# A change to a kernel

A Trainium2 kernel in Tile. Each change is traced through the code before it is run; then its result is given, and at the end why.

## The inputs

From the reference program:

~~~python
D_MODEL = 1024
BATCH = 1
SEQ = 1024
DEPTH = 2
GRID_W = 64
CTX_LEN = 256
N_HEADS_A = 4
DH_A = 64
DV_A = 2 * DH_A
WIDTH_A = N_HEADS_A * DV_A
N_HEADS_B = 4
DK_B = 64
DV_B = 64
WIDTH_BK = N_HEADS_B * DK_B
WIDTH_B = N_HEADS_B * DV_B
FN_GROUPS = 4
FN_GROUP_DIM = 64
WIDTH_C = FN_GROUPS * FN_GROUP_DIM
MIX_WIDTH = WIDTH_A + WIDTH_B + WIDTH_C
PROJ_SIZES = (WIDTH_A, WIDTH_A, WIDTH_A, WIDTH_BK, WIDTH_BK, WIDTH_BK, WIDTH_B, WIDTH_B, WIDTH_C)
PROJ_WIDTH = 3 * WIDTH_A + 3 * WIDTH_BK + 2 * WIDTH_B + WIDTH_C
D_FF = 2816
CONV_W = 3
Q_BLOCK = 128
CHUNK = 64
ROPE_BASE = 10000.0
EPS = 1e-6
kernel_name = 'hybrid_diffattn_hgrn2_fnet_convffn_dit'
_drawn_inputs = setup_inputs
def setup_inputs(seed: int = 0) -> dict:
    key = jax.random.key(seed)
    ks = jax.random.split(key, 20)
    f32 = jnp.float32
    def nrm(k, shape, s):
        return s * jax.random.normal(k, shape, f32)
    return {
        'x': nrm(ks[0], (BATCH, SEQ, D_MODEL), 1.0),
        'c': nrm(ks[1], (BATCH, D_MODEL), 1.0),
        'ctx': nrm(ks[2], (BATCH, CTX_LEN, D_MODEL), 1.0),
        'c_ctx': nrm(ks[3], (D_MODEL,), 1.0),
        'w_ada': nrm(ks[4], (DEPTH, D_MODEL, 6 * D_MODEL), 0.5 * D_MODEL ** -0.5),
        'b_ada': nrm(ks[5], (DEPTH, 6 * D_MODEL), 0.02),
        'norm1_w': 1.0 + nrm(ks[6], (DEPTH, D_MODEL), 0.05),
        'norm2_w': 1.0 + nrm(ks[7], (DEPTH, D_MODEL), 0.05),
        'w_in': nrm(ks[8], (DEPTH, D_MODEL, PROJ_WIDTH), D_MODEL ** -0.5),
        'lam_qk': nrm(ks[9], (DEPTH, 4, DH_A), 0.1),
        'subln_w': 1.0 + nrm(ks[10], (DEPTH, DV_A), 0.05),
        'lb_param': nrm(ks[11], (DEPTH, 2, WIDTH_BK), 0.5),
        'hgrn_norm_w': 1.0 + nrm(ks[12], (DEPTH, DV_B), 0.05),
        'w_fnet': nrm(ks[13], (DEPTH, WIDTH_C, WIDTH_C), WIDTH_C ** -0.5),
        'w_out': nrm(ks[14], (DEPTH, MIX_WIDTH, D_MODEL), MIX_WIDTH ** -0.5),
        'w_up': nrm(ks[15], (DEPTH, D_MODEL, 2 * D_FF), D_MODEL ** -0.5),
        'conv_w': jnp.array([0.0, 1.0, 0.0], f32)[None, :, None] + nrm(ks[16], (DEPTH, CONV_W, 2 * D_FF), 0.2),
        'conv_b': nrm(ks[17], (DEPTH, 2 * D_FF), 0.02),
        'w_down': nrm(ks[18], (DEPTH, D_FF, D_MODEL), D_FF ** -0.5),
        'final_norm_w': 1.0 + nrm(ks[19], (D_MODEL,), 0.05),
    }
def setup_inputs(seed=0):
    import zlib
    import numpy as np
    out = dict(_drawn_inputs(seed))
    spreads = {}
    factors = {'norm1_w': 2.907,
     'lam_qk': 8.0,
     'subln_w': 4.249,
     'hgrn_norm_w': 8.0,
     'conv_b': 6.539,
     'norm2_w': 4.65}
    for name, (base, spread) in spreads.items():
        noise = np.random.default_rng([zlib.crc32(name.encode()), seed]).standard_normal(out[name].shape)
        drawn = base * np.exp(spread * noise) if base else spread * noise
        out[name] = __import__('jax').numpy.asarray(drawn.astype(out[name].dtype))
    for name, factor in factors.items():
        out[name] = (out[name] * factor).astype(out[name].dtype)
    return out
~~~

## The kernel

This version passes the check below. Parts that the changes do not touch are left out, as marked.

~~~python
import math
from contextlib import ExitStack
import concourse.bass as bass
import concourse.tile as tile
from concourse import mybir
from concourse._compat import with_exitstack
F32 = mybir.dt.float32
BF16 = mybir.dt.bfloat16
F32R = mybir.dt.float32r
AF = mybir.ActivationFunctionType
ALU = mybir.AluOpType
AX = mybir.AxisListType
PSUM = bass.MemoryType.PSUM
P = 128
D = 1024
KD = D // P
CTX = 256
LAT = 1024
T = CTX + LAT
DEPTH = 2
# ... lines 21 to 29 left out
NF = DFF // P
EPS = 1e-6
LAT_CH = [(256, 512), (768, 512)]
CTX_CH = [(0, 256)]
# ... lines 34 to 57 left out
def backbone(ctx: ExitStack, tc: tile.TileContext, xt, cvec, wada, wada0, win, winv, wout, wup, wdown, wfn,
             small, lam4, cst, rope, dft, chm, out, dbg=None):
    nc = tc.nc
    V, S, G, PE, DMA = nc.vector, nc.scalar, nc.gpsimd, nc.tensor, nc.sync
    cp = ctx.enter_context(tc.tile_pool(name="const", bufs=1))
    wp = ctx.enter_context(tc.tile_pool(name="w", bufs=3))
    dp = ctx.enter_context(tc.tile_pool(name="dram", bufs=1, space=bass.MemoryType.DRAM))
    cs = cp.tile([P, NCST], F32, name="cs")
    sm = cp.tile([P, NSM], F32, name="sm")
    DMA.dma_start(out=sm, in_=small)
    DMA.dma_start(out=cs, in_=cst)
# ... lines 69 to 82 left out
    xmd = [dp.tile([KD, P, T], F32, name=f"xmd{l}") for l in range(DEPTH)]
    actd = [dp.tile([NF, P, T], F32, name=f"actd{l}") for l in range(DEPTH)]
    csd = dp.tile([2, D], F32, name="csd")
    mod = [[cp.tile([P, 48], F32, name=f"mod{l}_{s}") for s in range(2)] for l in range(DEPTH)]
# ... lines 87 to 93 left out
    def modcol(l, s, part, k):
        return mod[l][s][:, part * 8 + k: part * 8 + k + 1]
    def load_w(src, n=1024):
        raw = wp.tile([P, 1024], F32, tag="wr", bufs=2, name="wr")
        DMA.dma_start(out=raw[:, :n], in_=src)
        hi = wp.tile([P, 1024], F32R, tag="wh", name="wh")
        S.copy(out=hi[:, :n], in_=raw[:, :n])
        lo = wp.tile([P, 1024], F32R, tag="wl", bufs=2, name="wl")
        G.tensor_tensor(out=lo[:, :n], in0=raw[:, :n], in1=hi[:, :n], op=ALU.subtract)
        return hi, lo
    def terms3(kw):
        first, second = [], []
        for w, c, h in kw:
# ... lines 107 to 123 stand in the diff
        for s in range(2):
            t = pool.tile([P, D], F32, tag=f"cb{s}", bufs=1, name="cb")
            DMA.dma_start(out=t, in_=cvec[s].partition_broadcast(P))
            silus.append(S.activation(out=t, in_=t, func=AF.Silu))
            DMA.dma_start(out=csd[s:s + 1], in_=t[0:1])
            cb.append(t)
        ct = pool.tile([P, KD, 2], F32, tag="ct", bufs=1, name="ct")
        silus.append(S.activation(out=ct, in_=sm[:, SM["c"]:SM["c"] + 16].rearrange("p (k s) -> p k s", s=2), func=AF.Silu))
# ... lines 132 to 136 left out
        ws, raws = [], []
        for i in range(4):
# ... lines 139 to 143 left out
            for j in range(2):
                raw = places[2 + j]
# ... lines 146 to 148 left out
        for i in range(4):
            n0 = i * 2
            for j in range(2):
                raw, n = raws[i * 2 + j], 8 + n0 + j
# ... lines 153 to 189 left out
        n0, n1 = tiles[0], tiles[-1] + 1
        for si in s:
# ... lines 192 to 196 left out
    def ada_halves(pool, l, conds, tiles):
        part = pool.tile([P, 2, 4, len(tiles)], F32, tag="part", name="part")
        for q in range(4):
            cb = pool.tile([P, 2, 256], F32, tag="kts", bufs=2, name="cq")
            for si in conds:
                DMA.dma_start(out=cb[:, si, :], in_=csd[si, q * 256:(q + 1) * 256].partition_broadcast(P))
            for i in range(0, len(tiles), 2):
                raw = pool.tile([P, 2, 256], F32, tag="kts", bufs=2, name="adaq")
                DMA.dma_start(out=raw, in_=wada[l, tiles[i]:tiles[i] + 2, :, q * 256:(q + 1) * 256].rearrange("i p k -> p i k"))
                for j in range(2):
                    for si in conds:
                        junk = pool.tile([P, NLEV, CH], F32, tag="mk", bufs=2, name="adaj")[:, 0:4, :]
                        V.scalar_tensor_tensor(out=junk.rearrange("p l t -> p (l t)"), in0=raw[:, j, :], scalar=1.0, in1=cb[:, si, :], op0=ALU.mult, op1=ALU.mult,
                                               accum_out=part[:, si, q, i + j:i + j + 1])
                yield
        n0, n1 = tiles[0], tiles[-1] + 1
        for si in conds:
            m = mod[l][si][:, n0:n1]
            V.tensor_tensor(out=m, in0=part[:, si, 0], in1=part[:, si, 1], op=ALU.add)
            for q in (2, 3):
                V.tensor_tensor(out=m, in0=m, in1=part[:, si, q], op=ALU.add)
            mod_bias(l, si, n0, n1)
# ... lines 219 to 224 left out
        V.tensor_tensor(out=mod[l][s][:, n0:n1], in0=mod[l][s][:, n0:n1], in1=sm[:, o + n0:o + n1], op=ALU.add)
    def mod_scale(l, s, which, k0=0, k1=KD):
        o = SM["n1" if which == 0 else "n2", l]
        part = 1 if which == 0 else 4
        V.scalar_tensor_tensor(out=scl[l][s][:, which * 8 + k0:which * 8 + k1], in0=mod[l][s][:, part * 8 + k0:part * 8 + k1],
                               scalar=1.0, in1=sm[:, o + k0:o + k1], op0=ALU.add, op1=ALU.mult)
    def ranges(with_ctx):
        return [(256, 1024, 0)] + ([(0, 256, 1)] if with_ctx else [])
    class Rstd:
        def __init__(self, acc, tmp):
            self.acc, self.tmp, self.seen, self.more = acc, tmp, set(), {}
        def add(self, x, t0, n, eng=None):
            r = slice(t0, t0 + n)
            if t0 in self.seen:
                sq = self.tmp(n)
                S.activation(out=sq[:, :n], in_=x[:, r], func=AF.Square)
                if eng is PE:
                    self.more.setdefault(t0, []).append(sq)
                    return
                (eng or V).tensor_tensor(out=self.acc[:, r], in0=self.acc[:, r], in1=sq[:, :n], op=ALU.add)
            else:
                self.seen.add(t0)
                S.activation(out=self.acc[:, r], in_=x[:, r], func=AF.Square)
        def finish(self, ps, t0, n):
            r = self.acc[:, t0:t0 + n]
            parts = [r] + self.more.get(t0, [])
            for i, a in enumerate(parts):
                PE.matmul(ps[:, :n], lhsT=ones, rhs=a[:, :n], start=(i == 0), stop=(i == len(parts) - 1))
            S.activation(out=r, in_=ps[:, :n], func=AF.Ln, scale=1.0 / D, bias=eps_t)
            S.activation(out=r, in_=r, func=AF.Exp, scale=-0.5)
    def four(name, side):
        es = ExitStack()
# ... lines 257 to 263 stand in the diff
                hh, hl = hs[k]
                t = tmp()[:, :n]
# ... lines 266 to 272 stand in the diff
                    S.activation(out=t, in_=t, func=AF.Identity, bias=bias)
                    S.copy(out=hh[:, r], in_=t)
                    G.tensor_tensor(out=hl[:, r], in0=t, in1=hh[:, r], op=ALU.subtract)
    def spill(ep, dst):
        def f(ps, t0, n):
            st = ep.tile([P, 512], F32, tag="st", name="st")
            S.copy(out=st[:, :n], in_=ps)
# ... lines 280 to 286 left out
    def opening(l, hs, ep, pops, ws, steps):
        nts = OPEN
        acc, done = {}, {}
        for ks, chunks in steps:
            for t0, n in chunks:
                for k in ks:
                    for (nt, isq), w in zip(nts, ws):
# ... lines 294 to 296 left out
                        if key not in acc:
                            acc[key], done[key] = pops[t0 >= CTX].tile([P, 512], F32, tag="o", name="o"), 0
                        for a, b in terms3([(w, k * P, hs[k])]):
                            PE.matmul(acc[key][:, :n], lhsT=a, rhs=b[:, t0:t0 + n], start=(done[key] == 0), stop=(done[key] == 3 * KD - 1))
                            done[key] += 1
                for nt, isq in nts:
                    if done.get((nt, t0)) == 3 * KD:
                        spill(ep, pj[l][0, isq])(acc[nt, t0][:, :n], t0, n)
    def mixers(l, hs, hpool, epool, ep, hside, oside):
        last = l == DEPTH - 1
# ... lines 307 to 322 stand in the diff
                    for k in range(4):
                        for wi, hi in ((0, 0), (0, 1), (1, 0)):
                            terms.append((wi, hs[i * 4 + k][hi], w[wi][:, k * 256:(k + 1) * 256]))
                terms.sort(key=lambda x: x[0])
                for i in range(0, T // P, 2):
                    ps = psg.tile([P, 2, 256], F32, tag="g", name="gv")
                    for z in range(2):
                        for m, (_, a, b) in enumerate(terms):
                            PE.matmul(ps[:, z, :], lhsT=a[:, (i + z) * P:(i + z + 1) * P], rhs=b, start=(m == 0), stop=(m == len(terms) - 1))
# ... lines 332 to 346 stand in the diff
                    for i in range(2):
                        gemm(WT[22 + i], qch, spill(ep, ud[l][i]), ada)
                    mark("hgrn1")
                    hgrn_pair(l, 1, gp, psx, gemm, gemm_v, both, qch)
                    mark("fill1")
                    gemm_v(0, ada)
                    head(2, ada)
                    for _ in ada:
                        pass
                zpools = [tc.tile_pool(name=f"za{l}", bufs=1, side=oside)]
# ... lines 357 to 366 left out
                def late(h):
# ... lines 368 to 372 left out
                    for isq in range(2):
                        for t0, n in ([] if isq and last else CTX_CH) + [(CTX + a, W) for a in range(0, LAT, W)]:
                            cs_ = slice(t0, t0 + n)
                            raw = rpp.tile([P, W], F32, tag="raw", bufs=nb, name="raw")
# ... lines 377 to 401 left out
                with tc.tile_pool(name=f"fnet{l}", bufs=1, side=oside) as fp:
# ... lines 403 to 411 left out
        zpools.append(tc.tile_pool(name=f"zb{l}", bufs=1, side=oside))
# ... lines 413 to 418 left out
        with tc.tile_pool(name=f"att{l}", bufs=2, side=hside) as ap, tc.tile_pool(name=f"psa{l}", bufs=2, space=PSUM) as pst, \
                tc.tile_pool(name=f"psb{l}", bufs=2, space=PSUM) as ptt, \
                tc.tile_pool(name=f"ropes{l}", bufs=1, side=hside) as rp:
            rps.append(rp)
            mark("att")
            early, over = attention(l, ap, zs, lambda h: zs.append(late(h)), pst, ptt)
# ... lines 425 to 427 left out
        with tc.issue_after(early.ins):
            ms = [load_merge(l, k, mtile(pool, tag), last) for k, pool, tag in places]
# ... lines 430 to 432 left out
        G.tensor_scalar(out=mp[:, 0, :n], in0=x[:, :n], scalar1=1.0, scalar2=None, op0=ALU.mult)
        G.tensor_tensor(out=mp[:, 1, :n], in0=x[:, :n], in1=mp[:, 0, :n], op=ALU.subtract)
        DMA.dma_start(out=mgd[l][k, :, :, t0:t0 + n].rearrange("i p t -> p i t"), in_=mp[:, :, :n].bitcast(F32))
    def merge_scaled(l, k, t0, n, ps, scale, pool, tag, bufs):
        mp = pool.tile([P, 2, 512], F32R, tag=tag, bufs=bufs, name="mp")
        S.activation(out=mp[:, 0, :n], in_=ps[:, :n], func=AF.Copy, scale=scale)
        V.scalar_tensor_tensor(out=mp[:, 1, :n], in0=ps[:, :n], scalar=scale, in1=mp[:, 0, :n], op0=ALU.mult, op1=ALU.subtract)
        DMA.dma_start(out=mgd[l][k, :, :, t0:t0 + n].rearrange("i p t -> p i t"), in_=mp[:, :, :n].bitcast(F32))
    def load_merge(l, k, m, last):
        for t0, n in LAT_CH + ([] if last else CTX_CH) if k == NH - 1 else [(CTX, LAT) if last else (0, T)]:
            DMA.dma_start(out=m[:, :, t0:t0 + n].bitcast(F32), in_=mgd[l][k, :, :, t0:t0 + n].rearrange("i p t -> p i t"))
        return k, (m[:, 0, :], m[:, 1, :])
# ... lines 445 to 483 stand in the diff
        S.activation(out=w[:, :n], in_=w[:, :n], func=AF.Exp, scale=-1.0)
        S.activation(out=w[:, :n], in_=w[:, :n], func=AF.Ln, bias=one_t)
        g = gp.tile([P, 512], F32, tag="g", bufs=2, name="g")
        V.scalar_tensor_tensor(out=g[:, :n], in0=ps, scalar=0.0, in1=w[:, :n], op0=ALU.min, op1=ALU.subtract)
# ... lines 488 to 490 left out
    def hgrn_pair(l, p, gp, psx, gemm, gemm_v, both, qch):
        last = l == DEPTH - 1
        NCK = T // CH
# ... lines 494 to 498 left out
        ds = gp.tile([P, 2, NCK, CH], F32, tag="ds", name="ds")
# ... lines 500 to 536 left out
        for t0, n in segs(both):
# ... lines 538 to 566 left out
        S.activation(out=dec, in_=tb, func=AF.Exp)
# ... lines 568 to 573 left out
        before = [{orders[d][i]: orders[d][i - 1] for i in range(1, NCK)} for d in range(2)]
        for t0, n in segs(qch):
# ... lines 576 to 592 left out
                    E = gp.tile([P, 2, SG], F32, tag="E", bufs=2, name="E")
# ... lines 594 to 661 left out
        DMA.dma_start(out=wf, in_=wfn[l])
        cm = fp.tile([P, 2, 2, P], F32, name="cm")
        DMA.dma_start(out=cm, in_=chm)
        for t0, L, s in ranges(with_ctx):
# ... lines 666 to 695 left out
                u2 = fp.tile([P, 3], F32, tag="u2", bufs=2, name="u2")
# ... lines 697 to 730 left out
        last = l == DEPTH - 1
        q0 = 256 if last else 0
        def prep(h):
            if len(zs) == h:
                more(h)
            zk, zq, zl = zs[h]
            vt = ap.tile([P, T // P, P], F32, tag="vt", name="vt")
            anchor[h] = DMA.dma_start(out=vt, in_=vd[l][h // 2, :, h % 2 * P:(h % 2 + 1) * P].rearrange("(g p) v -> p g v", p=P))
            oh = ap.tile([P, 10, P], F32, tag="oh", name="oh")
            st = ap.tile([P, 4, 10], F32, tag="st", name="st")
            heads[h] = {"zk": zk, "zq": zq, "zl": zl, "vt": vt, "oh": oh, "st": st}
# ... lines 742 to 800 left out
                w["at"] = ap.tile([P, 10, P], F32, tag="at", name="at")
# ... lines 802 to 808 left out
        def product(i):
            h, qs = work[i]
            w, hd = keep[i], heads[h]
            m, a = len(qs), qs[0]
            op = ptt.tile([P, 2, P], F32, tag="t", name="op")
            nb = w["nk"] // P
            for k in range(m):
                for j in range(nb):
                    heads["mm"] = PE.matmul(op[:, k, :], lhsT=w["at"][:, k * nb + j, :], rhs=hd["vt"][:, j, :], start=(j == 0), stop=(j == nb - 1))
            V.tensor_copy(out=hd["oh"][:, a:a + m, :], in_=op[:, :m, :])
            for qt in qs:
                jk = ap.tile([P, P], F32, tag="jk", name="jk")
                S.activation(out=jk, in_=hd["oh"][:, qt, :], func=AF.Square, accum_out=hd["st"][:, 2, qt:qt + 1])
# ... lines 822 to 858 left out
    class Blocks:
# ... lines 860 to 864 left out
        def room(self, pool):
            xt = [pool.tile([P, 512], F32R, tag=f"xt{i}", name="xt") for i in range(16)]
            hs = self.hs
# ... lines 868 to 870 left out
        def scaled(self, k, r, s):
            x = self.xs[k][:, r]
            V.scalar_tensor_tensor(out=x, in0=x, scalar=scl[self.l][s][:, 8 + k:9 + k], in1=self.rs[:, r], op0=ALU.mult, op1=ALU.mult)
            return x
        def parts(self, x, bias, hi, lo):
            S.activation(out=hi, in_=x, func=AF.Identity, bias=bias)
            V.scalar_tensor_tensor(out=lo, in0=x, scalar=bias, in1=hi, op0=ALU.add, op1=ALU.subtract)
        def add(self, chunk):
            t0, n = chunk
            l, xs, r = self.l, self.xs, slice(t0, t0 + n)
# ... lines 881 to 892 stand in the diff
            b2 = self.b2 = [modcol(l, 0, 3, 4 + k) for k in range(4)]
            b11, b12, b22 = ([xs[i + k][:, h] for k in range(4)] for i, h in ((0, H0), (0, H1), (4, H1)))
# ... lines 895 to 905 stand in the diff
                self.split(V, b11[k], self.T2[k])
            for k in range(4):
                V.scalar_tensor_tensor(out=b12[k], in0=b22[k], scalar=self.db[:, k:k + 1], in1=b12[k], op0=ALU.add, op1=ALU.subtract)
# ... lines 909 to 918 stand in the diff
            eng.tensor_tensor(out=to[1], in0=x, in1=to[0], op=ALU.subtract)
        def fourth(self, pool):
# ... lines 921 to 947 stand in the diff
                try:
                    rest.send(after.ins)
                except StopIteration:
                    pass
        turn_w = [0]
        def split(x, r=slice(0, 1024)):
            turn_w[0] += 1
            h = wp.tile([P, 1024], F32R, tag="wh", name="wh")
            w = nrm.tile([P, 1024], F32R, tag="wl2", bufs=1, name="wl") if turn_w[0] % 3 == 0 else wp.tile([P, 1024], F32R, tag="wl", bufs=2, name="wl")
            S.copy(out=h[:, r], in_=x[:, r])
            V.tensor_tensor(out=w[:, r], in0=x[:, r], in1=h[:, r], op=ALU.subtract)
            return h, w
        def bank(name):
            return psp.tile([P, 512], F32, tag="s", name=name)
        def product(ps, w, c, ops, first):
            todo = [(w[i], k, ops[k][j]) for i, k, j in [(0, k, j) for k in range(4) for j in range(2)] + [(1, k, 0) for k in range(4)]]
            for i, (a, k, b) in enumerate(todo):
                PE.matmul(ps, lhsT=a[:, c + k * P:c + (k + 1) * P], rhs=b, start=(first and i == 0), stop=(i == len(todo) - 1), skip_group_check=True)
        def context(w):
            if last:
                return None
            ps = pcp.tile([P, 256], F32, tag="gc", bufs=2, name="gc")
            for h in range(2):
                product(ps, w, h * 512, [tuple(x[:, 0:256] for x in hs[h * 4 + k]) for k in range(4)], h == 0)
            return ps
        class Job:
            pass
        def load(j):
            j.r2 = nrm.tile([P, 1024], F32, tag="wr2", bufs=2 if last else 1, name="wr2")
# ... lines 977 to 989 stand in the diff
            product(j.A, j.w1, 512, blocks.B21, True)
            j.c1 = context(j.w1)
        def sums(j):
            a11, a12, a21, a22 = j.r1[:, q1], j.r1[:, q2], j.r2[:, q1], j.r2[:, q2]
            V.tensor_tensor(out=q[:, q2], in0=a21, in1=a22, op=ALU.add)
            V.tensor_tensor(out=q[:, q1], in0=q[:, q2], in1=a11, op=ALU.subtract)
# ... lines 996 to 1001 stand in the diff
            j.B = bank("pB")
            def p6():
                product(j.E, w, 0, blocks.T2, False)
                S.copy(out=u1[:, q2], in_=j.E)
            def p5():
                product(j.B, w, 512, blocks.T1, True)
                S.copy(out=u2[:, q2], in_=j.B)
            for x in (p5, p6) if j.f == 0 else (p6, p5):
                x()
        def third(j):
            w = split(j.r1)
            product(j.E, w, 0, blocks.T3, False)
# ... lines 1014 to 1030 stand in the diff
            return cvs[turn_cv[0] % len(cvs)]
        def conv(nt, u, c):
            cv = nextcv()
            tap = [sm[:, cw + nt * 3 + j:cw + nt * 3 + j + 1] for j in range(3)]
            for src, t0, n in ([] if last else [(c, 0, 256)]) + [(u, 256, 1024)]:
                S.activation(out=cv[:, t0:t0 + n], in_=src, func=AF.Identity, scale=tap[1], bias=sm[:, cb + nt:cb + nt + 1])
                V.scalar_tensor_tensor(out=cv[:, t0 + 1:t0 + n], in0=src[:, 0:n - 1], scalar=tap[0], in1=cv[:, t0 + 1:t0 + n], op0=ALU.mult, op1=ALU.add)
                done = V.scalar_tensor_tensor(out=cv[:, t0:t0 + n - 1], in0=src[:, 1:n], scalar=tap[2], in1=cv[:, t0:t0 + n - 1], op0=ALU.mult, op1=ALU.add)
            return cv, done
        def gate(j):
            j.g, done = conv(j.f, u1, j.c1)
            fill(done, 1)
        def close(j):
            v, done = conv(NF + j.f, u2, j.c2)
            fill(done, 1)
            silu = S.activation(out=j.g[:, lo:], in_=j.g[:, lo:], func=AF.Silu)
            if j.f == NF - 1:
                with tc.issue_after(silu.ins):
                    S.preload_act_table_set("natural_log_exp_and_others")
            G.tensor_tensor(out=v[:, lo:], in0=j.g[:, lo:], in1=v[:, lo:], op=ALU.mult)
            DMA.dma_start(out=actd[l][j.f, :, lo:], in_=v[:, lo:])
# ... lines 1052 to 1069 stand in the diff
                fourth(before)
            if not ahead:
# ... lines 1072 to 1090 stand in the diff
        def fill(after, n):
            for _ in range(n):
                try:
                    rest.send(after.ins)
                except StopIteration:
                    pass
        def down(fs):
            ws = [(load_w(wdown[l, f]), a) for f, a in fs]
            for d in range(KD):
                terms = terms3([(w, d * P, act) for w, act in ws])
                for t0, n in LAT_CH + ([] if last else CTX_CH):
                    r = slice(t0, t0 + n)
                    ps = psp.tile([P, 512], F32, tag="s", name="gl") if t0 else pcp.tile([P, 256], F32, tag="gc", bufs=2, name="gc")
                    for j, (a, b) in enumerate(terms):
                        PE.matmul(ps[:, :n], lhsT=a, rhs=b[:, r], start=(j == 0), stop=(j == len(terms) - 1))
                    done = V.scalar_tensor_tensor(out=xs[d][:, r], in0=ps[:, :n], scalar=modcol(l, 0 if t0 else 1, 5, d), in1=xs[d][:, r],
                                                  op0=ALU.mult, op1=ALU.add)
                fill(done, d % 2)
        def down_last(fs, norm):
            ws = [(load_w(wdown[l, f]), a) for f, a in fs]
            before = None
            chunks = LAT_CH[:1] + [(768, 256), (1024, 256)] if last else LAT_CH + CTX_CH
            for ci, (t0, n) in enumerate(chunks):
                r = slice(t0, t0 + n)
                step = 4 if ci == 0 else 1
                for d0 in range(0, KD, step):
# ... lines 1117 to 1122 left out
                    for d in dd:
                        V.scalar_tensor_tensor(out=xs[d][:, r], in0=pss[d], scalar=modcol(l, 0 if t0 else 1, 5, d), in1=xs[d][:, r],
                                               op0=ALU.mult, op1=ALU.add)
                        norm.add(xs[d], t0, n, G if ci < 2 and d % 2 == 0 else PE if t0 == 1024 and d > 3 else V)
                        if before and d == (3 if n == 512 else 6):
                            norm.finish(psp.tile([P, 512], F32, tag="s", name="ss"), *before)
                before = (t0, n)
            return before
# ... lines 1131 to 1150 stand in the diff
    prepool = tc.tile_pool(name="pre0", bufs=1, side="right")
    pre = prepool.__enter__()
    n1 = tc.tile_pool(name="n1", bufs=1, side="right")
    np_ = n1.__enter__()
    wpool, wps = four("wa", "left")
    pspool, pops, ps0 = open_psum(0)
    mark("norm1_0")
    norm = Rstd(np_.tile([P, T], F32, tag="acc", name="acc"), lambda n: np_.tile([P, 512], F32, tag="sq", bufs=3, name="sq"))
    def ntmp():
# ... lines 1160 to 1166 left out
    def finish_x(t0, n):
        norm.finish(ps0.tile([P, 512], F32, tag="a", bufs=2, name="ss"), t0, n)
# ... lines 1169 to 1184 left out
    hs = htiles(hps)
    epool = tc.tile_pool(name="stage0", bufs=2, side="left")
    ep = epool.__enter__()
    def steps0():
        there = {LAT_CH[0]: 0}
        for k in range(0, KD, 2):
# ... lines 1191 to 1197 stand in the diff
            if late:
                mark("norm1_0")
                norm_x(*late)
                finish_x(*late)
                there[late] = 0
    opening(0, hs, ep, pops, ws0, steps0())
    if True:
        lq = ntmp().rearrange("p (l i d) -> p l i d", l=DEPTH, d=DH)
        DMA.dma_start(out=lq, in_=lam4)
        lt = ntmp()[:, :256].rearrange("p (l i d) -> p l i d", l=DEPTH, d=DH)
        V.tensor_tensor(out=lt, in0=lq[:, :, 0:4:2, :], in1=lq[:, :, 1:4:2, :], op=ALU.mult)
        ls = pre.tile([P, DEPTH, 2], F32, tag="ls", name="ls")
        V.tensor_reduce(out=ls, in_=lt, axis=AX.X, op=ALU.add)
# ... lines 1211 to 1221 left out
        V.tensor_tensor(out=lw[:, 0, :], in0=x0, in1=x1, op=ALU.max)
        V.tensor_tensor(out=lw[:, 1, :], in0=x0, in1=lw[:, 0, :], op=ALU.subtract)
        V.tensor_tensor(out=lw[:, 2, :], in0=x1, in1=lw[:, 0, :], op=ALU.subtract)
# ... lines 1225 to 1229 left out
        V.tensor_tensor(out=lx[:, 0, :], in0=lx[:, 1, :], in1=lx[:, 2, :], op=ALU.add)
        S.activation(out=lx[:, 0, :], in_=lx[:, 0, :], func=AF.Ln)
        V.tensor_tensor(out=lbt[:, 0, :], in0=lw[:, 2, :], in1=lx[:, 0, :], op=ALU.subtract)
        V.tensor_tensor(out=lbt[:, 1, :], in0=lw[:, 1, :], in1=lx[:, 0, :], op=ALU.subtract)
        V.tensor_tensor(out=lbt[:, 2, :], in0=x0, in1=x1, op=ALU.subtract)
    for p_ in (n1, pspool, prepool, xpool):
        p_.__exit__(None, None, None)
# ... lines 1237 to 1246 stand in the diff
                    mod_scale(l, s, 1)
            n0 = n1
            yield
    def ada_rest(pool):
        cqs = [pool.tile([P, 256], F32, tag=f"cq{i}", name="cq") for i in range(2)]
        raws = [pool.tile([P, 256], F32, tag=f"adaq{i}", name="adaq") for i in range(2)]
        yield from ada_quarters(pool, 0, (0, 1), range(40, 48), cqs, raws)
# ... lines 1254 to 1263 left out
        t = pool.tile([P, LAT if latents else T], F32, tag=tag, name="xs")
# ... lines 1265 to 1267 left out
    for l in range(DEPTH):
        last = l == DEPTH - 1
        src = [xt[k] for k in range(KD)] if l == 0 else [xsd[k] for k in range(KD)]
        hside, oside = ("left", "right")[::1 - 2 * (l % 2)]
        ms, mpools, over = mixers(l, hs, hpool, epool, ep, hside, oside)
        held = []
        def pool(name, side, bufs=1):
            held.append(tc.tile_pool(name=f"{name}{l}", bufs=bufs, side=side))
# ... lines 1276 to 1278 left out
        nrm = pool("nrm", hside)
        base = len(held)
        pspool = tc.tile_pool(name=f"psbc{l}", bufs=8 if last else 6, space=PSUM)
        psp = pspool.__enter__()
        pcpool = tc.tile_pool(name=f"psc{l}", bufs=2, space=PSUM)
        pcp = pcpool.__enter__() if not last else None
        acc = nrm.tile([P, T], F32, name="acc")
        q = nrm.tile([P, 1024], F32, name="q")
        p1 = nrm.tile([P, 512], F32, name="p1")
        squares = {n: [t[:, a:a + n] for t, w in ((q, 1024), (p1, 512)) for a in range(0, w, n)] for n in (256, 512)}
        def norm_of():
            def tmp(n):
                squares[n].append(squares[n].pop(0))
                return squares[n][-1]
            return Rstd(acc, tmp)
        norm = norm_of()
        hs = [m for _, m in ms]
        place = tc.tile_pool(name=f"xt{l}", bufs=1, side=hside)
        xb, xa = (tc.tile_pool(name=f"x{n}{l}", bufs=1, side=oside) for n in "ba")
        xbp, xap = xb.__enter__(), xa.__enter__()
        xs = [columns((xap if k < 4 else xbp), f"x{k}", last) for k in range(KD)]
# ... lines 1300 to 1309 stand in the diff
            blocks.add(chunk)
            mark("wout")
        xa.__exit__(None, None, None)
        fourth = tc.tile_pool(name=f"t4{l}", bufs=1, side=hside)
        blocks.fourth(fourth.__enter__())
        xb.__exit__(None, None, None)
        fpool = tc.tile_pool(name=f"ffn{l}", bufs=1, side=oside)
        fp = fpool.__enter__()
# ... lines 1318 to 1324 stand in the diff
        xs = [columns(xp, f"x{k}", last) for k in range(KD)]
        late, norm = phase_down(l, xs, hs, psp, pcp, cvs, norm_of, acts, rest)
        rs = norm.acc
        for p_ in (fpool, *mpools):
            p_.__exit__(None, None, None)
        tp_ = pool("tmp", hside)
        def ftmp():
            return tp_.tile([P, T], F32, tag="t", bufs=3, name="t")
        if not last:
            pcpool.__exit__(None, None, None)
            pspool.__exit__(None, None, None)
            mark("norm1_1")
            for k in range(KD):
                DMA.dma_start(out=xsd[k][:, CTX:], in_=xs[k][:, CTX:])
            hpool, hps = four(f"h{l + 1}", oside)
# ... lines 1340 to 1353 stand in the diff
            opening(l + 1, hs, ep, pops, [load_w(win[l + 1, nt]) for nt, _ in OPEN], steps())
        else:
            mark("final")
            norm.finish(psp.tile([P, 512], F32, tag="s", name="ss"), *late)
            for t0, n in LAT_CH[:1] + [(768, 256), (1024, 256)]:
                for k in range(KD):
                    x = xs[k][:, t0:t0 + n]
# ... lines 1361 to 1401 left out
    for si, L in enumerate((LAT, CTX)):
# ... lines 1403 to 1410 left out
    for si, L in enumerate((LAT, CTX)):
# ... lines 1412 to 1471 left out
~~~

## The check

Each version is built for the chip and then run in the instruction-level simulator with its race detector on. The run must end, and the outputs must be finite and agree with the reference within bounds. A version can fail by a data race, a semaphore race, a deadlock, NaN or inf, wrong values, a read of memory that it has not written, or a refusal by the build. The simulator fills memory that was never written with NaN and refuses most reads of bytes that still belong to an earlier tile. Tile gives a tile its slot at its first write; tiles of one tag take their slots in the order in which the code first writes them, while other ready work may be reordered; a deadlock over slots is found when the kernel is built.

## Change 1, to the kernel above

~~~diff
--- before.py
+++ after.py
@@ -107,17 +107,12 @@
             first += [(w[0][:, c:c + P], h[0]), (w[0][:, c:c + P], h[1])]
             second.append((w[1][:, c:c + P], h[0]))
         return first + second
-    def ada_tiles(fp, l, s, tiles, cb, eng_of, junks):
+    def ada_tiles(fp, l, s, tiles, cb, junk):
         for n in tiles:
             raw = fp.tile([P, D], F32, tag="adaw", bufs=3, name="adaw")
             DMA.dma_start(out=raw, in_=wada[l, n])
             for si in s:
-                acc = mod[l][si][:, n:n + 1]
-                if eng_of() is V:
-                    V.scalar_tensor_tensor(out=junks[0], in0=raw, scalar=1.0, in1=cb[si], op0=ALU.mult, op1=ALU.mult, accum_out=acc)
-                else:
-                    G.tensor_tensor(out=junks[1], in0=raw, in1=cb[si], op=ALU.mult)
-                    S.activation(out=junks[1], in_=junks[1], func=AF.Copy, accum_out=acc)
+                V.scalar_tensor_tensor(out=junk, in0=raw, scalar=1.0, in1=cb[si], op0=ALU.mult, op1=ALU.mult, accum_out=mod[l][si][:, n:n + 1])
     silus = []
     def ada_start(pool, psp, wpools):
         cb = []
@@ -257,7 +252,7 @@
         return es, [es.enter_context(tc.tile_pool(name=f"{name}{i}", bufs=1, side=side)) for i in range(4)]
     def htiles(hps):
         return [tuple(hps[k // 2].tile([P, T], F32R, tag=f"{t}{k}", name=t) for t in ("hh", "hl")) for k in range(KD)]
-    def modulated(xs, rs, l, which, chunks, tmp, hs, ks=range(KD), even=0):
+    def modulated(xs, rs, l, which, chunks, tmp, hs, ks=range(KD), on_v=(0,)):
         for t0, n in chunks:
             s, r = 0 if t0 else 1, slice(t0, t0 + n)
             for k in ks:
@@ -266,7 +261,7 @@
                 bias = modcol(l, s, 0 if which == 0 else 3, k)
                 V.scalar_tensor_tensor(out=t, in0=xs[k][:, r], scalar=scl[l][s][:, which * 8 + k:which * 8 + k + 1], in1=rs[:, r],
                                        op0=ALU.mult, op1=ALU.mult)
-                if k % 2 == even:
+                if k % 2 in on_v:
                     S.activation(out=hh[:, r], in_=t, func=AF.Identity, bias=bias)
                     V.scalar_tensor_tensor(out=hl[:, r], in0=t, scalar=bias, in1=hh[:, r], op0=ALU.add, op1=ALU.subtract)
                 else:
@@ -307,16 +302,16 @@
         both = LAT_CH + CTX_CH
         qch = LAT_CH if last else both
         with tc.tile_pool(name=f"psx{l}", bufs=3, space=PSUM) as psx, tc.tile_pool(name=f"psg{l}", bufs=3, space=PSUM) as psg:
-            def gemm(nt, chunks, evac, also=()):
+            def gemm(nt, chunks, evac, also=iter(())):
                 w = load_w(win[l, nt])
                 for t0, n in chunks:
                     ps = psg.tile([P, 512], F32, tag="g", name="g")
                     for i, (a, b) in enumerate(terms3([(w, k * P, hs[k]) for k in range(KD)])):
                         PE.matmul(ps[:, :n], lhsT=a, rhs=b[:, t0:t0 + n], start=(i == 0), stop=(i == 3 * KD - 1))
                     evac(ps[:, :n], t0, n)
-                    for _ in also:
-                        break
-            def gemm_v(j, also=()):
+                    for _ in range(l + 1):
+                        next(also, None)
+            def gemm_v(j, also=iter(())):
                 ws = [load_w(winv[l, j, i]) for i in range(2)]
                 terms = []
                 for i, w in enumerate(ws):
@@ -332,15 +327,15 @@
                     st = ep.tile([P, 2, 256], F32, tag="st", name="st")
                     S.copy(out=st, in_=ps)
                     DMA.dma_start(out=vd[l][j, i * P:(i + 2) * P, :].rearrange("(g p) v -> p g v", p=P), in_=st)
-                    for _ in also:
-                        break
-            def head(h, also=()):
+                    for _ in range(l + 1):
+                        next(also, None)
+            def head(h, also=iter(())):
                 gemm(4 + h, both, spill(ep, pj[l][h, 0]), also)
                 gemm(h, qch, spill(ep, pj[l][h, 1]), also)
             if True:
                 with tc.tile_pool(name=f"hgrn{l}", bufs=1, side=oside) as gp:
                     mark("hgrn0")
-                    ada = ada_halves(gp, l, (0, 1) if l == 0 else (0,), range(16, 24))
+                    ada = ada_halves(gp, l, (0, 1), range(16, 24)) if l == 0 else ada_halves(gp, l, (0,), range(16, 32))
                     hgrn_pair(l, 0, gp, psx, gemm, gemm_v, both, qch)
                     mark("fill0")
                     head(1, ada)
@@ -445,39 +440,47 @@
     def wout_all(l, xs, ms, psp, pcp, xsrc, norm, ada, over, before_last):
         last = l == DEPTH - 1
         lo = 256 if last else 0
-        late = None
-        for ds in [[0, 1]] + [[d] for d in range(2, KD - 2)] + [[KD - 2, KD - 1]]:
-            ws = []
-            for d in ds:
-                DMA.dma_start(out=xs[d][:, lo:], in_=xsrc[d][:, lo:])
-                ws.append(load_w(wout[l, d]))
-            end = ds[-1] == KD - 1
-            if end:
+        ctx_ = [] if last else CTX_CH
+        def some(d, w, t0, n):
+            r = slice(t0, t0 + n)
+            ps = psp.tile([P, 512], F32, tag="s", name="gl") if t0 else pcp.tile([P, 256], F32, tag="gc", bufs=2, name="gc")
+            for i, (a, b) in enumerate(terms3([(w, k * P, m) for k, m in ms[:-1]]) + terms3([(w, k * P, m) for k, m in ms[-1:]])):
+                with tc.issue_after(over.ins):
+                    PE.matmul(ps[:, :n], lhsT=a, rhs=b[:, r], start=(i == 0), stop=(i == 3 * KD - 1))
+            V.scalar_tensor_tensor(out=xs[d][:, r], in0=ps[:, :n], scalar=modcol(l, 0 if t0 else 1, 2, d), in1=xs[d][:, r],
+                                   op0=ALU.mult, op1=ALU.add)
+            DMA.dma_start(out=xmd[l][d, :, r], in_=xs[d][:, r])
+            norm.add(xs[d], t0, n)
+        def finish(t0, n):
+            norm.finish(psp.tile([P, 512], F32, tag="s", name="ss"), t0, n)
+        def load(d):
+            DMA.dma_start(out=xs[d][:, lo:], in_=xsrc[d][:, lo:])
+            return load_w(wout[l, d])
+        for ds in [0, 1], [2], [3]:
+            ws = [load(d) for d in ds]
+            for t0, n in LAT_CH + ctx_:
+                for d, w in zip(ds, ws):
+                    some(d, w, t0, n)
+            if not last or ds != [2]:
+                next(ada, None)
+        for d in range(4, KD):
+            w = load(d)
+            for t0, n in ctx_ + LAT_CH[:1]:
+                some(d, w, t0, n)
+            if d % 2 if last else d < 6:
+                next(ada, None)
+        for d in range(4, KD):
+            some(d, load_w(wout[l, d]), *LAT_CH[1])
+            if d == 4:
+                for c in ctx_ + LAT_CH[:1]:
+                    finish(*c)
+                    yield c
+            if d == 5:
                 for _ in ada:
                     pass
-                before_last()
-            ctx_ = [] if last else CTX_CH
-            for t0, n in ctx_ + LAT_CH if end else LAT_CH + ctx_:
-                r = slice(t0, t0 + n)
-                for d, w in zip(ds, ws):
-                    ps = psp.tile([P, 512], F32, tag="s", name="gl") if t0 else pcp.tile([P, 256], F32, tag="gc", bufs=2, name="gc")
-                    for i, (a, b) in enumerate(terms3([(w, k * P, m) for k, m in ms[:-1]]) + terms3([(w, k * P, m) for k, m in ms[-1:]])):
-                        with tc.issue_after(over.ins):
-                            PE.matmul(ps[:, :n], lhsT=a, rhs=b[:, r], start=(i == 0), stop=(i == 3 * KD - 1))
-                    V.scalar_tensor_tensor(out=xs[d][:, r], in0=ps[:, :n], scalar=modcol(l, 0 if t0 else 1, 2, d), in1=xs[d][:, r],
-                                           op0=ALU.mult, op1=ALU.add)
-                    DMA.dma_start(out=xmd[l][d, :, r], in_=xs[d][:, r])
-                    if late:
-                        norm.finish(psp.tile([P, 512], F32, tag="s", name="ss"), *late)
-                        yield late
-                        late = None
-                    norm.add(xs[d], t0, n)
-                if end:
-                    late = (t0, n)
-            for _ in ds[:-1] or ds:
-                next(ada, None)
-        norm.finish(psp.tile([P, 512], F32, tag="s", name="ss"), *late)
-        yield late
+        before_last()
+        finish(*LAT_CH[1])
+        yield LAT_CH[1]
     def logsig(gp, ps, n, want_m):
         w = gp.tile([P, 512], F32, tag="w", bufs=2, name="w")
         S.activation(out=w[:, :n], in_=ps, func=AF.Abs)
@@ -881,12 +884,7 @@
             if t0 != H1.start:
                 s = 0 if t0 else 1
                 for k in range(KD):
-                    x, to, bias = self.scaled(k, r, s), [h[:, r] for h in self.hs[k]], modcol(l, s, 3, k)
-                    if k % 2:
-                        S.activation(out=x, in_=x, func=AF.Identity, bias=bias)
-                        self.split(G, x, to)
-                    else:
-                        self.parts(x, bias, *to)
+                    self.parts(self.scaled(k, r, s), modcol(l, s, 3, k), *(h[:, r] for h in self.hs[k]))
                 return
             o = 3 * 8
             V.tensor_tensor(out=self.db, in0=mod[l][0][:, o + 4:o + 8], in1=mod[l][0][:, o:o + 4], op=ALU.subtract)
@@ -895,11 +893,8 @@
             self.t2 = b11
             for k in range(4):
                 self.scaled(k, H1, 0)
-                if k % 2:
-                    V.scalar_tensor_tensor(out=b11[k], in0=b12[k], scalar=modcol(l, 0, 3, k), in1=b11[k], op0=ALU.add, op1=ALU.subtract)
-                else:
-                    V.tensor_tensor(out=b11[k], in0=b12[k], in1=b11[k], op=ALU.subtract)
-                self.split(G, b11[k], self.T1[k])
+                V.tensor_tensor(out=b11[k], in0=b12[k], in1=b11[k], op=ALU.subtract)
+                self.split(V, b11[k], self.T1[k])
             for k in range(4):
                 self.scaled(4 + k, H1, 0)
                 V.scalar_tensor_tensor(out=b11[k], in0=b22[k], scalar=b2[k], in1=b11[k], op0=ALU.add, op1=ALU.subtract)
@@ -909,10 +904,7 @@
                 self.split(G, b12[k], self.T3[k])
             b21 = [xs[4 + k][:, H0] for k in range(4)]
             for k in range(4):
-                if k % 2:
-                    V.tensor_tensor(out=b21[k], in0=b21[k], in1=b11[k], op=ALU.subtract)
-                else:
-                    V.scalar_tensor_tensor(out=b21[k], in0=b21[k], scalar=b2[k], in1=b11[k], op0=ALU.add, op1=ALU.subtract)
+                V.scalar_tensor_tensor(out=b21[k], in0=b21[k], scalar=b2[k], in1=b11[k], op0=ALU.add, op1=ALU.subtract)
                 self.parts(b22[k], b2[k], *self.B22[k])
         def split(self, eng, x, to):
             S.copy(out=to[0], in_=x)
@@ -921,27 +913,21 @@
             self.T4 = [tuple(pool.tile([P, 512], F32R, tag=f"t4{k}{i}", name="t4") for i in range(2)) for k in range(4)]
             for k in range(4):
                 self.split(G, self.xs[4 + k][:, H0], self.T4[k])
-    def prep_act(l, hs, raw, f, late=None):
-        last = l == DEPTH - 1
-        DMA.dma_start(out=raw[:, 256 if last else 0:], in_=actd[l][f, :, 256 if last else 0:])
+    def load_act(l, raw, f):
+        lo = 256 if l == DEPTH - 1 else 0
+        DMA.dma_start(out=raw[:, lo:], in_=actd[l][f, :, lo:])
+        return raw
+    def prep_act(l, hs, raw, f):
+        lo = 256 if l == DEPTH - 1 else 0
         ah, al = hs[f % KD]
-        def some(r):
-            S.copy(out=ah[:, r], in_=raw[:, r])
-            G.tensor_tensor(out=al[:, r], in0=raw[:, r], in1=ah[:, r], op=ALU.subtract)
-        if late is None:
-            some(slice(256 if last else 0, T))
-        else:
-            some(slice(256, T))
-            if not last:
-                late.append(lambda: some(slice(0, 256)))
+        S.copy(out=ah[:, lo:], in_=raw[:, lo:])
+        G.tensor_tensor(out=al[:, lo:], in0=raw[:, lo:], in1=ah[:, lo:], op=ALU.subtract)
         return ah, al
-    def phase_up(l, blocks, psp, pcp, fp, nrm, q, p1, cvs, rest):
+    def phase_up(l, blocks, psp, pcp, nrm, q, p1):
         last = l == DEPTH - 1
         lo = 256 if last else 0
         cw, cb = SM["cw", l], SM["cb", l]
         hs = blocks.hs
-        next(rest, None)
-        u1, u2 = (fp.tile([P, 1024], F32, name=t) for t in ("u1", "u2"))
         q1, q2 = slice(0, 512), slice(512, 1024)
         def fill(after, n):
             for _ in range(n):
@@ -977,13 +963,12 @@
             DMA.dma_start(out=j.r2, in_=wup[l, NF + j.f])
         def begin(f):
             j = Job()
-            j.f = f
+            j.f, j.c2 = f, None
             j.r1 = wp.tile([P, 1024], F32, tag="wr", bufs=2, name="wr")
             DMA.dma_start(out=j.r1, in_=wup[l, f])
             j.w1 = split(j.r1)
             j.E = bank("pE")
             product(j.E, j.w1, 0, blocks.B11, True)
-            S.copy(out=p1, in_=j.E)
             return j
         def more(j):
             j.A = bank("pA")
@@ -996,6 +981,7 @@
             V.tensor_tensor(out=a11, in0=a11, in1=a21, op=ALU.subtract)
             V.tensor_tensor(out=a12, in0=a12, in1=q[:, q1], op=ALU.subtract)
         def first(j):
+            S.copy(out=p1, in_=j.E)
             V.tensor_tensor(out=u1[:, q1], in0=j.A, in1=p1, op=ALU.add)
         def second(j):
             w = split(q)
@@ -1014,17 +1000,14 @@
             V.tensor_tensor(out=u2[:, q2], in0=j.E, in1=u2[:, q2], op=ALU.add)
             product(j.B, w, 512, blocks.B22, False)
             fill(V.tensor_tensor(out=u1[:, q2], in0=j.B, in1=u1[:, q2], op=ALU.add), 1)
+        def second_context(j):
+            w = split(j.r2, q2 if last and j.f else slice(0, 1024))
+            j.c2 = context(w)
+            return w
         def fourth(j):
-            w = split(j.r2, q2 if last and j.f else slice(0, 1024))
-            if j.f == 0:
-                j.D = bank("pD")
-                for h, ops in enumerate((blocks.B11, blocks.B21)):
-                    product(j.D, w, h * 512, ops, h == 0)
-                S.copy(out=u2[:, q1], in_=j.D)
-            j.c2 = context(w)
-            if j.f:
-                product(j.E, w, 512, blocks.T4, False)
-                S.copy(out=u2[:, q1], in_=j.E)
+            w = second_context(j) if j.c2 is None else split(j.r2, q2)
+            product(j.E, w, 512, blocks.T4, False)
+            S.copy(out=u2[:, q1], in_=j.E)
         turn_cv = [0]
         def nextcv():
             turn_cv[0] += 1
@@ -1052,18 +1035,24 @@
         j = begin(0)
         load(j)
         more(j)
-        first(j)
-        fourth(j)
-        sums(j)
+        w = second_context(j)
+        j.D = bank("pD")
+        for h, ops in enumerate((blocks.B11, blocks.B21)):
+            product(j.D, w, h * 512, ops, h == 0)
         ahead = None
         if last:
             ahead = begin(1)
             load(ahead)
             more(ahead)
+        fp, cvs, rest = yield
+        next(rest, None)
+        u1, u2 = (fp.tile([P, 1024], F32, name=t) for t in ("u1", "u2"))
+        first(j)
+        S.copy(out=u2[:, q1], in_=j.D)
+        sums(j)
         second(j)
         third(j)
         gate(j)
-        late = []
         for f in range(1, NF):
             before, j = j, ahead or begin(f)
             if f > 1:
@@ -1072,19 +1061,21 @@
                 load(j)
                 more(j)
             ahead = None
+            if f == NF - 1:
+                second_context(j)
             close(before)
             first(j)
             sums(j)
             second(j)
             if f == NF - 1:
-                acts = [prep_act(l, hs, nextcv(), i, late) for i in range(2)]
+                acts = [prep_act(l, hs, raw, 0), prep_act(l, hs, load_act(l, nextcv(), 1), 1)]
             third(j)
+            if f == NF - 2:
+                raw = load_act(l, nextcv(), 0)
             gate(j)
         fourth(j)
-        for some in late:
-            some()
         close(j)
-        return acts
+        yield acts
     def phase_down(l, xs, hs, psp, pcp, cvs, norm_of, acts, rest):
         last = l == DEPTH - 1
         lo = 256 if last else 0
@@ -1131,20 +1122,19 @@
         for d in range(KD):
             DMA.dma_start(out=xs[d][:, lo:], in_=xmd[l][d, :, lo:])
         def prep(f):
-            return f, prep_act(l, hs, cvs[f % len(cvs)], f)
+            return f, prep_act(l, hs, load_act(l, cvs[f % len(cvs)], f), f)
         todo = list(enumerate(acts)) + [prep(f) for f in (2, 3)]
-        for f in range(0, NF - 2, 2):
-            down(todo[:2])
-            todo = todo[2:]
-            todo += [prep(f_) for f_ in range(f + 4, min(f + 6, NF))]
+        n = len(todo)
+        for size in [1] + [2] * 9:
+            down(todo[:size])
+            todo = todo[size:]
+            while len(todo) < 4 and n < NF:
+                todo.append(prep(n))
+                n += 1
         for _ in rest:
             pass
         norm = norm_of()
         return down_last(todo, norm), norm
-    turn = [0]
-    def eng():
-        turn[0] += 1
-        return G if turn[0] % 3 == 1 else V
     xpool = tc.tile_pool(name="x0", bufs=1, side="right")
     xp = xpool.__enter__()
     xs = [xp.tile([P, T], F32, tag=f"x{k}", name="xs") for k in range(KD)]
@@ -1191,7 +1181,7 @@
             late = {2: LAT_CH[1], 4: CTX_CH[0]}.get(k)
             for c, k0 in there.items():
                 mark("mod1_0")
-                modulated(xs, norm.acc, 0, 0, [c], ntmp, hs, range(k0, k + 2), 2 if c[0] == 256 else 0)
+                modulated(xs, norm.acc, 0, 0, [c], ntmp, hs, range(k0, k + 2), () if c[0] == 256 else (0,))
                 mark("open0")
                 yield range(k0, k + 2), [c]
                 there[c] = k + 2
@@ -1237,10 +1227,10 @@
     def ada_wout(pool, l):
         cond = (0, 1) if l == 0 else (0,)
         cb = load_c([pool.tile([P, D], F32, tag=f"cb{i}", name="cb") for i in cond])
-        junks = [pool.tile([P, D], F32, tag=f"junk{i}", name="junk") for i in range(2)]
-        n0 = 24
-        for n1 in (28, 31, 34, 37, 40) if l == 0 else (29, 34, 40, 44, 48):
-            ada_tiles(pool, l, cond, range(n0, n1), cb, eng, junks)
+        junk = pool.tile([P, D], F32, tag="junk", name="junk")
+        n0 = 24 if l == 0 else 32
+        for n1 in (28, 31, 34, 37, 40) if l == 0 else (36, 40, 43, 46, 48):
+            ada_tiles(pool, l, cond, range(n0, n1), cb, junk)
             for s in cond:
                 mod_bias(l, s, n0, n1)
                 if n1 == 40:
@@ -1300,10 +1290,12 @@
         blocks = Blocks(l, xs, norm.acc, hs, nrm.tile([P, 4], F32, tag="db", name="db"))
         mark("ada")
         ada = ada_wout(pool("ada", hside), l)
+        up = phase_up(l, blocks, psp, pcp, nrm, q, p1)
         def before_last():
             while len(held) > base:
                 close()
             blocks.room(place.__enter__())
+            next(up)
         mark("wout")
         for chunk in wout_all(l, xs, ms, psp, pcp, src, norm, ada, over, before_last):
             mark(f"norm2_{l}")
@@ -1318,7 +1310,7 @@
         mark(f"ffn_{l}")
         cvs = [fp.tile([P, T], F32, name=f"cv{i}") for i in range(2)] + [acc]
         rest = none(None) if last else ada_rest(fp)
-        acts = phase_up(l, blocks, psp, pcp, fp, nrm, q, p1, cvs, rest)
+        acts = up.send((fp, cvs, rest))
         fourth.__exit__(None, None, None)
         place.__exit__(None, None, None)
         xp = pool(f"x{l + 1}_", hside)
@@ -1340,14 +1332,14 @@
             hs = htiles(hps)
             epool = tc.tile_pool(name=f"stage{l + 1}", bufs=2, side=oside)
             ep = epool.__enter__()
-            modulated(xs, rs, l + 1, 0, LAT_CH, ftmp, hs)
+            modulated(xs, rs, l + 1, 0, LAT_CH, ftmp, hs, on_v=(0, 1))
             pspool, pops, ps0 = open_psum(l + 1)
             def steps():
                 mark("open1")
                 yield range(KD), LAT_CH[:1]
                 norm.finish(ps0.tile([P, 512], F32, tag="a", bufs=2, name="ss"), *late)
                 mark("norm1_1")
-                modulated(xs, rs, l + 1, 0, [late], ftmp, hs)
+                modulated(xs, rs, l + 1, 0, [late], ftmp, hs, on_v=(0, 1))
                 mark("open1")
                 yield range(KD), LAT_CH[1:]
                 yield range(KD), [late]
~~~

### Trace

1. The hunks, in order.
- `ada_tiles`: only the V form stays, one `junk`, writing `mod[l][si]`.
- `modulated`: `even` becomes `on_v`.
- `gemm`, `gemm_v`, `head`: `also` becomes an iterator, stepped `l + 1` times.
- `ada_halves` in layer 1 covers `range(16, 32)`; `part` is wider.
- `wout_all`: split in two passes, two chunks yielded at `d == 4`, `before_last` moved after the matmuls.
- `Blocks.add`: biases kept out of `xs`; `split` on V for `T1`.
- `prep_act` is split from `load_act`.
- `phase_up`: a generator started in `before_last`; `p1` copy, `D`, `c2` (tags `s`, `gc`) moved.
- `phase_down`: sizes `[1] + [2] * 9`; `eng` removed.
- `ada_wout`: new bounds. Callers: `up.send`, `on_v=(0, 1)`.

2. Are modulation columns ready at the `d == 4` yield? `blocks.add` reads part 3 (24..31) and `scl` at 8+k, filled by `mod_scale(l, s, 1)` at `n1 == 40`. Layer 0 bounds 28, 31, 34, 37, 40: `next(ada)` runs after [0,1], [2], [3], d=4, d=5, so five trips reach 40. Layer 1 bounds 36, 40, 43...: trips after [0,1] and [3] reach 40, and columns 16..31 come from `ada_halves`, drained by `for _ in ada: pass`. Closed.

3. Does a `kts` slot stay held across `hgrn_pair(l, 1, ...)`? `kts` has 2 slots and `cq` keeps one through its quarter. Layer 1 before `hgrn1`: head(1) gives 3+2 chunks, the two WT gemms 2+2, so 9 chunks. Before the change: 9 steps, 4 per quarter, so `cq` of q=2 is live. After: 18 steps, 8 per quarter, again q=2 live. Layer 0: 12 steps, 4 per quarter, unchanged. The held count is the same. `part` grows from 2·4·8·4 = 256 to 512 bytes, small; that pool's total cannot be formed.

4. Does `blocks.add` overwrite wout operands? `hs = [m for _, m in ms]`, so hs columns 0:768 are overwritten at the yield. By then every d from 0 to 7 has had its context and (256, 512) matmuls emitted; those left (d=5..7) read columns 768:1280. Tile orders the writes after the earlier reads. This add returns before touching anything from `room`. Closed.

5. Does bias algebra hold? `scaled` leaves no bias. T1 = b12 − b11 cancels the common bias; T2 = b22 + b2 − T1; T3 = b22 + db − b12 with db = b2 − b1; T4 = b21 + b2 − T2. All k now agree. Operands are SBUF on V. Closed by `V.scalar_tensor_tensor(out=b21[k], ... scalar=b2[k] ...)`.

6. Does the first part of `phase_up` read anything unready? It uses B11, B21 and the context columns, written by the two earlier adds, after `room`. It leaves `q` and `p1` alone, which `norm.add` uses as squares; the `p1` copy now sits in `first(j)`, before `second` adds to `j.E`. `u1`, `u2`, `cvs`, `rest` are bound after `yield` and used only after it. Banks in layer 1: E0, A0, D0, E1, A1 held, then `ss`, then B0: at most 7 of 8. Layer 0: E0, A0, D0, `ss`, B0 of 6. Closed.

7. `gc` has 2 slots. At f = 21 `fourth(before)` made c2(20), `more(j)` made c1(21), and `second_context(j)` makes c2(21) ahead of `close(before)`, the reader of c2(20). Is that a cycle? `close(before)` needs `u2`, c2(20), `j.g` and a cv buffer, none from c2(21) or from its `wh` split. So it can be scheduled while c2(21) waits for the slot. No cycle. In layer 1 `j.c2` stays None and `fourth` splits `r2` again; `sums` does not write `r2` in the printed lines, so this is redundant only.

8. cv rotation of 3: at f=20, close(19)=b, raw=c, gate(20)=a; at f=21, close(20)=b, `prep_act(raw)` reads c, then `load_act(nextcv(), 1)` reloads c, gate(21)=a, close(21)=b. No live buffer is overwritten; actd[0] and actd[1] were stored earlier. The full-width write of hs[0], hs[1] follows c2(21), the last context read in layer 0. Closed.

9. `phase_down` counts. NF = 2816/128 = 22. `todo` starts with 0..3, n=4. First trip: `down([0])`, leaving 1, 2, 3, and prep(4) makes four. Second: `down([1, 2])`, leaving 3, 4, then prep 5, 6. A middle trip, the sixth: down takes 9, 10, leaves 11, 12, preps 13, 14. Last: down takes 17, 18; `todo` is 19, 20 plus prep(21) if n allows. n was 21 after the previous refill (17..20 held), so prep(21) runs and n = 22. Consumed: 1 + 18 = 19. So `down_last(todo, norm)` gets three entries: 19, 20, 21. Before the change ten pairs were consumed and it got two. The hs slots f % 8 are 3, 4, 5, distinct.

10. What does `down_last` hold? `ws = [(load_w(wdown[l, f]), a) for f, a in fs]` makes three (hi, lo) pairs before the chunk loop. In `load_w`, `wh` takes the pool's `bufs=3`: three hi fit. But `lo = wp.tile([P, 1024], F32R, tag="wl", bufs=2, name="wl")` has two slots. `wr` has two as well, but each raw is dead after its own subtract, so it recycles. Is lo(19) dead before lo(21) is written? The weights are made once and serve every chunk: `for ci, (t0, n) in enumerate(chunks)` and every d. The matmul lines (1117 to 1122) are left out, but the shown `ws` is the only weight source, and the product needs every weight of every f in each output.

11. Can the scheduler get round it by running all uses of lo(19) first? Its last uses belong to the third chunk's outputs. In layer 0 the `s` tag has 6 slots; the first chunk alone needs eight 512-column outputs. None can finish its sum and be evacuated by the `V.scalar_tensor_tensor` into `xs[d]` without the third weight's lo term, so banks are not freed and later chunks cannot start. lo(21)'s first write waits for lo(19) or lo(20) to be released; that release waits for matmuls that need banks; those banks wait for matmuls reading lo(21). The cycle is closed. The 2 MiB PSUM of the Trainium skill's page "PSUM — Partial Sum Buffer" (8 banks per partition) cannot hold the 24 outputs of all chunks either.

12. Does an earlier wl2 tile help? `wl2` is used only in `phase_up`'s `split`, not in `load_w`. `down` with size 1 or 2 needs at most two lo tiles and is safe; only the triple is short.

13. Weighing: modulation, aliasing, algebra, the generator hand-over and the `gc` order all close. The one certain fault is three simultaneously live `wl` tiles on two slots, reached in layer 0's `down_last` on any schedule. Slot cycles are found when the kernel is built, so a deadlock is the forecast. The remaining doubt lies in the left-out matmul lines.

Verdict before the run: it deadlocks (chance of passing: 8 in 100).

### Result

The version deadlocked.

~~~text
DeadlockException: Deadlock detected!
Tile gl_16089 (needed by I-16097, InstMatmult from kernel.py::1113) is waiting for a slot of tag 's' of pool 'psbc0' (bufs=6); all of that tag's slots are held by gl_16036, gl_16037, gl_16038, gl_16039, gl_16087, gl_16088.
Tile wr_16480 (needed by I-16481, InstDMACopy from kernel.py::98) is waiting for a slot of tag 'wr' (without tag= or offset=, a tile's tag is its name) of pool 'w' (bufs=2); all of that tag's slots are held by wr_16030, wr_16474.
Tile wl_16034 (needed by I-16035, InstTensorTensor from kernel.py::102) is waiting for a slot of tag 'wl' (without tag= or offset=, a tile's tag is its name) of pool 'w' (bufs=2); all of that tag's slots are held by wl_16022, wl_16028.
Tile wh_16476 (needed by I-16477, InstTensorCopy from kernel.py::100) is waiting for a slot of tag 'wh' (without tag= or offset=, a tile's tag is its name) of pool 'w' (bufs=3); all of that tag's slots are held by wh_16020, wh_16026, wh_16032.
If the tiles on a line above must be live at the same time, raise bufs= for their tag or give some of them another tag.
  line 1459, in kernel: with _tile.TileContext(nc, schedule_with_timeline_sim=True) as tc:
~~~

## Trying a fix

Steps 9 to 11 found it: `wl_16034` is the third low part, behind `wl_16022` and `wl_16028` on two slots, while six `gl` tiles fill `s` of `psbc0`. `[1] + [2] * 9` consumes 19 of 22; one more single step leaves `down_last` its former pair.

~~~diff
--- before.py
+++ after.py
@@ -1126,5 +1126,5 @@
         todo = list(enumerate(acts)) + [prep(f) for f in (2, 3)]
         n = len(todo)
-        for size in [1] + [2] * 9:
+        for size in [1] + [2] * 9 + [1]:
             down(todo[:size])
             todo = todo[size:]
~~~

The sizes now sum to 20, so `down_last` gets blocks 20 and 21: two `wl` and two `wh` tiles, within 2 and 3 slots. The extra `down` takes block 19 alone, and `n` is already 22, so nothing more is prepared. No tile grows. What remains is a fault that the deadlock hid, most likely in layer 1 or in the numbers, since the build stopped in layer 0. Chance of passing: 85 in 100.

The patched version passed the check.

The run confirms the patch: the build gets past `down_last`, and layer 1 and the values, which the forecast left open, pass the check; the patched version was not run on a chip. The fault is cured, with no line of the change undone. Given up is a three-block finish: block 19 gets its own `down`. Apart from `opening`, whose weight count `OPEN` is left out, no other printed place keeps three low parts of `load_w` alive.

## Why change 1 failed

The rule that decides the case comes from the check's text: Tile gives a tile its slot at its first write, so a third low part needs a slot that an earlier one has left. `down_last` reads each of its weights again for later chunks, and none leaves in time. Before the change, `range(0, NF - 2, 2)` took twenty blocks in ten pairs, and the pair left over fitted the `bufs=2` of `wl` exactly.

On a chip. The build stops while the instructions are being ordered, so no program exists and nothing reaches a chip.

The trace in hindsight. The forecast was right. Step 9 decided it with the count of three, and steps 10 and 11 turned that into the cycle over `wl` and the banks.

Step 1 says "two chunks yielded at `d == 4`". That holds for layer 0 only: in layer 1 `ctx_` is empty, so `ctx_ + LAT_CH[:1]` yields one. Step 6's "the two earlier adds" has the same slip. So has step 4's "hs columns 0:768" with its context matmuls: in layer 1 only columns 256:768 are overwritten at the yield, and there are no context matmuls. None of these affects the finding.

Step 11 rested on the left-out matmul lines of `down_last`, which the message now bears out. Step 3's pool total stayed open in the trace. The patched version keeps the wider `part`, the `gc` order and the generator hand-over, and passes the check.

To carry over. When a loop's batch sizes change, sum them against the item count and see how many items the final consumer receives. Compare that remainder with the `bufs` of every tag it keeps live at once, the low-part tag as well as the high-part one.
